# A change to a kernel

A Trainium2 kernel in raw Bass. Each change is traced through the code before it is run; then its result is given, and at the end why.

## The inputs

From the reference program:

~~~python
D_MODEL = 2048
BATCH = 1
SEQ = 512
DEPTH = 1
DEC_BATCH = 8
DEC_SEQ = 8
PAST_LEN = 4096
PAGE_SIZE = 128
N_META = 16
MIX_WIDTH = D_MODEL
GDN_HEAD_DIM = 128
GDN_HEADS = (MIX_WIDTH // 2) // GDN_HEAD_DIM
GDN_KEY_W = GDN_HEADS * GDN_HEAD_DIM
GDN_VAL_W = GDN_HEADS * GDN_HEAD_DIM
HG_HEAD_DIM = 128
HG_EXPAND = 128
HG_HEADS = (MIX_WIDTH - GDN_VAL_W) // HG_HEAD_DIM
HG_KEY_W = HG_HEADS * HG_EXPAND
HG_VAL_W = HG_HEADS * HG_HEAD_DIM
CONV_W = 4
CHUNK = 64
D_FF = 4 * D_MODEL
EPS = 1e-6
SPLIT_SIZES = (GDN_KEY_W, GDN_KEY_W, GDN_VAL_W, GDN_VAL_W, GDN_HEADS, GDN_HEADS,
               HG_KEY_W, HG_KEY_W, HG_VAL_W, HG_VAL_W)
N_IN = 2 * GDN_KEY_W + 2 * GDN_VAL_W + 2 * GDN_HEADS + 2 * HG_KEY_W + 2 * HG_VAL_W
kernel_name = "hymba_gdn_hgrn2_decoder_step"
_drawn_inputs = setup_inputs
def setup_inputs(seed: int = 0) -> dict:
    key = jax.random.key(seed)
    ks = jax.random.split(key, 20)
    f32 = jnp.float32
    nrm = lambda k, shape, s: jax.random.normal(k, shape, f32) * s
    dt = jnp.exp(jax.random.uniform(ks[9], (DEPTH, GDN_HEADS), f32)
                 * (math.log(0.1) - math.log(0.001)) + math.log(0.001))
    return {
        "x_prompt": nrm(ks[0], (BATCH, SEQ, D_MODEL), 1.0),
        "x_sample": nrm(ks[1], (DEC_BATCH, DEC_SEQ, D_MODEL), 1.0),
        "state_gdn_conv": nrm(ks[2], (DEPTH, DEC_BATCH, CONV_W - 1, 3 * GDN_KEY_W), 1.0),
        "state_gdn": nrm(ks[3], (DEPTH, DEC_BATCH, GDN_HEADS, GDN_HEAD_DIM, GDN_HEAD_DIM), 0.1),
        "state_hgrn": nrm(ks[4], (DEPTH, DEC_BATCH, HG_HEADS, HG_EXPAND, HG_HEAD_DIM), 0.5),
        "meta_tokens": nrm(ks[5], (N_META, D_MODEL), 1.0),
        "norm1_w": 1.0 + nrm(ks[6], (DEPTH, D_MODEL), 0.02),
        "w_in": nrm(ks[7], (DEPTH, D_MODEL, N_IN), D_MODEL ** -0.5),
        "conv_w": nrm(ks[8], (DEPTH, CONV_W, 3 * GDN_KEY_W), 0.5),
        "a_log": jnp.log(jax.random.uniform(ks[10], (DEPTH, GDN_HEADS), f32, 1.0, 16.0)),
        "dt_bias": dt + jnp.log(-jnp.expm1(-dt)),
        "gdn_norm_w": 1.0 + nrm(ks[11], (DEPTH, GDN_HEAD_DIM), 0.02),
        "hgrn_lb": nrm(ks[12], (DEPTH, HG_KEY_W), 0.1),
        "hgrn_norm_w": 1.0 + nrm(ks[13], (DEPTH, HG_HEAD_DIM), 0.02),
        "w_out": nrm(ks[14], (DEPTH, MIX_WIDTH, D_MODEL), MIX_WIDTH ** -0.5),
        "norm2_w": 1.0 + nrm(ks[15], (DEPTH, D_MODEL), 0.02),
        "w_up": nrm(ks[16], (DEPTH, D_MODEL, D_FF), D_MODEL ** -0.5),
        "w_down": nrm(ks[17], (DEPTH, D_FF, D_MODEL), D_FF ** -0.5),
        "final_norm_w": 1.0 + nrm(ks[18], (D_MODEL,), 0.02),
    }
def setup_inputs(seed=0):
    import zlib
    import numpy as np
    out = dict(_drawn_inputs(seed))
    spreads = {}
    factors = {'gdn_norm_w': 6.81, 'hgrn_norm_w': 6.804, 'norm2_w': 3.26, 'final_norm_w': 2.834}
    for name, (base, spread) in spreads.items():
        noise = np.random.default_rng([zlib.crc32(name.encode()), seed]).standard_normal(out[name].shape)
        drawn = base * np.exp(spread * noise) if base else spread * noise
        out[name] = __import__('jax').numpy.asarray(drawn.astype(out[name].dtype))
    for name, factor in factors.items():
        out[name] = (out[name] * factor).astype(out[name].dtype)
    return out
~~~

## The kernel

This version passes the check below. Parts that the changes do not touch are left out, as marked.

~~~python
from contextlib import ExitStack
import concourse.bass as bass
from concourse import mybir
F32 = mybir.dt.float32
F32R = mybir.dt.float32r
U8 = mybir.dt.uint8
ALU = mybir.AluOpType
ACT = mybir.ActivationFunctionType
AX = mybir.AxisListType
P = 128
D = 2048
KT = D // P
SB, ST = 8, 8
NS, NM, NP_ = SB * ST, 16, 512
T0 = NS + NM
N = T0 + NP_
HALF = N // 2
NW = 5
# ... lines 19 to 24 left out
PRE = TAPS - 1
USEQ = PRE + ST
UP0 = SB * USEQ
UW = UP0 + PRE + NM + NP_
CW = UW - PRE
# ... lines 30 to 33 left out
LEVELS = [1, 2, 4, 8, 16, 32, 64]
TN = N - NM
# ... lines 36 to 40 left out
PAIRS = UP_PAIRS + CHUNKS * KP
# ... lines 42 to 103 left out
FIRSTS = [(0, NS + 1, ST), (T0, N, 64)]
N_FIRST = sum(len(range(*r)) for r in FIRSTS)
SMALL = LEVELS[:6]
EDGE_STEPS = len(SMALL) * (3 + 2)
# ... lines 108 to 114 stand in the diff
        eng.wait_ge(steps.sem, h * steps.n + i)
    steps.done(eng.tensor_tensor(spare[:, 0:1], spare[:, 1:2], spare[:, 1:2], ALU.add), name)
class Steps:
    def __init__(self, sem, names):
        self.sem, self.names, self.n = sem, list(names), len(names)
        self.next = 0
        assert len(set(self.names)) == self.n
    def done(self, ins, name):
        assert self.names[self.next % self.n] == name, (self.names[self.next % self.n], name)
        self.next += 1
        ins.then_inc(self.sem, 1)
    def wait(self, eng, name, h):
        eng.wait_ge(self.sem, h * self.n + (self.names.index(name) + 1))
def spread(stages, first, last):
    n = len(stages)
    return {s: first + (i * (last - first)) // max(n - 1, 1) for i, s in enumerate(stages)}
# ... lines 131 to 139 stand in the diff
             **spread([f"l{b}" for b in LEVELS] + ["o", "out", "st0"], 24, 58)}
START_PE = ["turn0", "turn1", "conv_rows", "vec_rows"] + [f"turn{k}" for k in range(2, KT)] + ["rstd", "cols"]
START_ACT = ["ln", "exp", "a", "lb", "b_exp", "b_ln", "b_sig", "s_exp", "s_ln", "e_exp"]
START_DVE = ["zero", "x0", "x1", "params", "ssq0"] + [f"x{k}" for k in range(2, KT)] + ["ssum", "diag", "rstd", "lb0", "lb1", "lb2", "lb3",
             "one_lb", "dt", "clamp", "abs", "soft", "g", "b", "e_arg", "cols"]
GDN_PE = (["conv_in", "conv_out", "norms", "scores", "qs0", "ws0", "turn_v", "turn_k"] + T_STEPS[:8] + ["turn_r0"] + T_STEPS[8:]
          + ["p64", "tp64", "vn0", "o0", "st0"] + [f"{s}_{c}" for c in range(1, NW) for s in ("ws", "vn", "st", "o")]
# ... lines 147 to 157 stand in the diff
          + ["o0", "o", "osq", "oln", "oexp"])
# ... lines 159 to 165 stand in the diff
    with ctx:
        def sb(name, shape, dt=F32, stack=ctx):
            return stack.enter_context(nc.sbuf_tensor(name, shape, dt))
        def sem(name):
            return ctx.enter_context(nc.semaphore(name))
# ... lines 171 to 175 left out
        with ExitStack() as s:
            y = sb("y", [P, NW, D], stack=s)
        with ExitStack() as s:
# ... lines 179 to 186 left out
        ones = sb("ones", [P, P])
# ... lines 188 to 194 left out
        with ExitStack() as s:
# ... lines 196 to 199 left out
            ssq = sb("ssq", [P, NW, 2], stack=s)
            ssum = sb("ssum", [P, NW], stack=s)
        diag = x_tok[:, 0, 0:NW * P].rearrange("p (a b) -> p a b", a=NW)
# ... lines 203 to 208 stand in the diff
            hq, hf, hv, hz, ho = (sb(n, [P, N], stack=s) for n in ("hq", "hf", "hv", "hz", "ho"))
            last = sb("last", [P, (SB + 1) * PRE, 3], stack=s)
            hist_out = sb("hist_out", [3 * (SB + 1) * PRE, P], stack=s)
# ... lines 212 to 219 left out
            lb_tmp = sb("lb_tmp", [P, 2, HEADS], stack=s)
            conv_w = sb("conv_w_t", [P, TAPS, 3, HEADS], stack=s)
            hist_in = sb("hist_in", [3 * SB * PRE, P], stack=s)
# ... lines 223 to 228 stand in the diff
            causal = sb("causal", [P, NW, P], stack=s)
            seq_rows = sb("seq_rows", [P, SB + 1], stack=s)
            run = sb("run", [P, N], stack=s)
# ... lines 232 to 234 left out
        def at(*shape):
# ... lines 236 to 240 left out
            assert top[0] <= 12200
# ... lines 242 to 244 left out
        qkv = at(3, N)
        rs = at(2, N)
# ... lines 247 to 251 left out
        vn0 = r0T
# ... lines 253 to 255 left out
        gze = xl.rearrange("p a b -> p (a b)")[:, 0:N]
        conv_f = conv.rearrange("p a b -> p (a b)")
        gate_f = gate.rearrange("p a b -> p (a b)")
        eb, qe = (conv_f[:, i * N:i * N + N] for i in range(1, 3))
        qe_keb = tmp[:, 2 * N:2 * N + 2 * 3 * CW].rearrange("p (a n) -> p a n", a=2)
        kb, vb, keb = (gate_f[:, i * N:i * N + N] for i in range(3))
        vx = gate_f[:, 0:(SB + 1) * P].rearrange("p (a b) -> p a b", a=SB + 1)
        beta_row, b_row = (t.rearrange("p a b -> p (a b)")[:, 0:N] for t in (kdt, tT))
        go = qkv[:, 0, :]
        top[0] = 3 * CW
        hl, hb, hk = (at(N) for _ in range(3))
        hvx = at(SB + 1, P)
# ... lines 268 to 273 stand in the diff
            return part_mem[:, o:o + 2 * step].rearrange("p (a n) -> p a n", a=2)[:, :, 0:TH]
        with ExitStack() as s:
            xfin = sb("xfin", [P, KP - 1, 4, TH], stack=s)
        with ExitStack() as s:
            forms_a = sb("forms_a", [P, 3, 2, KP, TH], F32R, stack=s)
            with ExitStack() as s2:
                sq = sb("sq", [P, 2, TN], stack=s2)
# ... lines 281 to 283 left out
            with ExitStack() as s2:
# ... lines 285 to 293 left out
                stage = sb("stage", [P, FORMS + 1, TH], stack=s2)
# ... lines 295 to 313 left out
        mx = ctx.enter_context(nc.psum_tensor("mx", [P, 4, 512], F32))
# ... lines 315 to 342 left out
        s_mask = sem("masks_built")
# ... lines 344 to 390 left out
        gpe, gact, gdve, gpool = (Steps(sem("gdn_pe"), GDN_PE), Steps(sem("gdn_act"), GDN_ACT),
                                  Steps(sem("gdn_dve"), GDN_DVE), Steps(sem("gdn_pool"), GDN_POOL))
        hpe, hact, hdve = (Steps(sem("hg_pe"), HG_PE), Steps(sem("hg_act"), HG_ACT), Steps(sem("hg_dve"), HG_DVE))
# ... lines 394 to 396 left out
        dset = Steps(sem("dve_settled"), [f"l{b}" for b in SMALL[:-1]] + ["diag", "l32", "l64"])
# ... lines 398 to 404 left out
        def _(sp):
            xs, xm, xp = io["x_sample"].rearrange("b t d -> (b t) d"), io["meta_tokens"], io["x_prompt"][0]
            def load_x(q):
                cols = slice(512 * q, 512 * q + 512)
                sp.dma_start(x_tok[0:NS, 0, cols], xs[:, cols]).then_inc(s_x[q], 16)
                sp.dma_start(x_tok[NS:T0, 0, cols], xm[:, cols]).then_inc(s_x[q], 16)
                sp.dma_start(x_tok[:, 1:NW, cols], xp[:, cols].rearrange("(c p) d -> p c d", p=P)).then_inc(s_x[q], 16)
# ... lines 412 to 451 left out
            gdve.wait(sp, "last", HEADS - 1)
# ... lines 453 to 474 left out
            for i, (k0, k1) in enumerate(((4, 5), (5, KP))):
                for j in range(2):
                    rows = slice(2 * k0 + j, 2 * k1 + j - 1, 2)
                    sp.dma_start(x1_half(j, 0)[:, k0:k1, 0:NS], xT_dram[:, rows, 0:NS]).then_inc(s_xT[i], 16)
                    sp.dma_start(x1_half(j, 0)[:, k0:k1, NS:TH], xT_dram[:, rows, T0:NM + TH]).then_inc(s_xT[i], 16)
                    sp.dma_start(x1_half(j, 1)[:, k0:k1, :], xT_dram[:, rows, NM + TH:N]).then_inc(s_xT[i], 16)
# ... lines 481 to 553 left out
            for c in range(NW):
                rows = NS if c == 0 else P
                dst = ys if c == 0 else yp[c - 1]
                sp.wait_ge(s_fin_act, c + 1)
                sp.dma_start(dst[:, 0:D // 2], y[0:rows, c, 0:D // 2]).then_inc(s_out, 16)
                sp.wait_ge(s_fin_dve, c + 1)
                sp.dma_start(dst[:, D // 2:D], y[0:rows, c, D // 2:D]).then_inc(s_out, 16)
            sp.wait_ge(s_out, 32 * NW)
        @block.gpsimd
        def _(pool):
            step = [0]
            def built(ins):
                step[0] += 1
                ins.then_inc(s_mask, 1)
                pool.wait_ge(s_mask, step[0])
            def keep(ap, pattern, base, mult, op=ALU.is_ge, fill=0.0):
                built(pool.affine_select(out=ap, in_=ap, compare_op=op, fill=fill, base=base, pattern=pattern,
                                         channel_multiplier=mult))
# ... lines 572 to 580 stand in the diff
            def cols(ap, h):
                return ap[:, h * P:h * P + P]
            pool.dma_start(hist_in[:, :], cols(hist, 0)).then_inc(s_hist, 16)
            built(pool.memset(dt_bias[:, :], 0.0))
            built(pool.memset(a_exp[:, :], 0.0))
            pool.dma_start(dt_bias[HEADS:16, :], io["dt_bias"].rearrange("a n -> n a")).then_inc(s_rates, 16)
            pool.dma_start(a_exp[HEADS:16, :], io["a_log"].rearrange("a n -> n a")).then_inc(s_rates, 16)
            built(pool.memset(run[:, :], 1.0))
            built(pool.memset(seq(run)[:, :, 0:1], 0.0))
            built(pool.memset(run[:, NS:NS + 1], 0.0))
            built(pool.memset(run[:, T0:N].rearrange("p (c t) -> p c t", c=4)[:, :, 0:1], 0.0))
            built(pool.memset(causal[:, :, :], 1.0))
# ... lines 593 to 632 left out
            def hist_load(h):
                gpe.wait(pool, "conv_in", h)
                pool.dma_start(hist_in[:, :], cols(hist, h + 1)).then_inc(s_hist, 16)
# ... lines 636 to 647 left out
            def gdn_side(h, first):
                gact.wait(pool, "conv_out", h)
                settle(pool, pool_spare[:, 0:2], gset, "hist_out", h)
                pool.dma_start(cols(hist_s, h), hist_out[0:3 * SB * PRE, :]).then_inc(s_hist_out, 16)
                pool.dma_start(cols(hist_p, h), hist_out[3 * SB * PRE:, :]).then_inc(s_hist_out, 16)
                gdve.wait(pool, "at", h)
                for b in INV[:-1]:
                    if b == 2:
                        if not first:
                            gpe.wait(pool, "p32", h - 1)
# ... lines 658 to 672 left out
                pool.dma_start(mixed(h, 0), go[:, :]).then_inc(s_gmix, 16)
            def hg_side(h):
# ... lines 675 to 681 left out
                hdve.wait(pool, f"sc_{NW - 1}", h)
# ... lines 683 to 685 left out
                hdve.wait(pool, "a16", h)
# ... lines 687 to 689 left out
                hdve.wait(pool, "y", h)
                settle(pool, pool_spare[:, 2:4], hset, "y", h)
                if not (isinstance(h, int) and h == HEADS - 1):
                    pool.dma_start(mixed(h, HEADS), ho[:, :]).then_inc(s_hmix, 16)
                hdve.wait(pool, "sb", h)
# ... lines 695 to 721 left out
            for m in range(KT):
# ... lines 723 to 727 left out
                if m == 0:
                    pool.tensor_copy(sq_sum[:, :], sq[:, 0, :]).then_inc(s_sqs, 1)
                elif m < KT - 1:
                    pool.wait_ge(s_sqs, m)
                    pool.tensor_tensor(sq_sum[:, :], sq_sum[:, :], sq[:, m % 2, :], ALU.add).then_inc(s_sqs, 1)
# ... lines 733 to 774 left out
        def bank(i, a, n, rows=P):
# ... lines 776 to 787 left out
        def _(pe):
            mm = pe.matmul
# ... lines 790 to 829 left out
                if k % UK == UK - 1:
                    ins.then_inc(s_unit, 1)
            pe.wait_ge(s_mask, 1)
            def warm(n):
# ... lines 834 to 840 stand in the diff
                if k < KT:
                    turn_x(k)
                if k == 1:
                    warm(WARM_AT[k])
# ... lines 845 to 847 left out
            def spread_rstd():
                cdve.wait(pe, "diag", 0)
                cdve.wait(pe, "x15", 0)
                mm(bank(0, 0, T0), ones[:, :], diag[:, 0, 0:T0], start=True, stop=True)
# ... lines 852 to 861 stand in the diff
                cact.wait(pe, "e_exp", 0)
                for c in range(NW):
                    pe.transpose(bank(0, 16 * c, 16), win(b_rows, c), ident[0:16, 0:16])
                for c in range(NW):
                    ins = pe.transpose(bank(1, 16 * c, 16), win(bag2, c), ident[0:16, 0:16])
                cpe.done(ins, "cols")
# ... lines 868 to 873 left out
            def gdn(stage, h, first):
                W = lambda steps, name: steps.wait(pe, name, h)
                if stage in ("gates", "gates_z"):
                    pass
                elif stage == "conv_out":
                    W(gdve, "last")
                    if not first:
                        hdve.wait(pe, "sb", h - 1)
                    gpe.done(pe.transpose(bank(0, 0, P, 3 * (SB + 1) * PRE), last[:, :, :].rearrange("p q j -> p (q j)"),
                                          ident[:, :]), "conv_out")
                elif stage == "norms":
                    W(gact, "square")
# ... lines 886 to 893 stand in the diff
                    for o, right, made in ((0, kb, "kb"), (NW * P, qkv[:, 0, :], "qn")):
                        W(gdve, made)
                        for c in range(NW):
                            ins = mm(mxf[:, o + c * P:o + c * P + P], win(qkv[:, 1, :], c), win(right, c),
                                     start=True, stop=True)
                    gpe.done(ins, "scores")
                elif stage == "turn_v":
                    W(gdve, "at")
                    gpe.done(turns(0, lambda c: win(vb, c), range(1, NW)), "turn_v")
                elif stage == "turn_k":
                    W(gdve, "qkd")
                    gpe.done(turns(1, lambda c: win(qkv[:, 1, :], c), range(NW)), "turn_k")
                elif stage in ("qs0", "ws0"):
# ... lines 907 to 963 left out
                elif stage == "stb":
# ... lines 965 to 967 left out
                    for i in range(2):
                        half = slice(32 * i, 32 * i + 32)
# ... lines 970 to 975 left out
                elif stage[:2] == "vn":
                    c = int(stage[3:])
                    W(gdve, f"r_{c}")
                    gpe.done(mm(bank(1, P * (c - 1), P), tT[:, c, :], r, start=True, stop=True), stage)
                elif stage[:3] == "st_":
                    c = int(stage[3:])
                    W(gact, f"vn_{c}")
                    gpe.done(mm(bank(2, P * (c - 1), P), kdt[:, c, :], vn, start=True, stop=True), stage)
                    if c == 1:
                        W(gdve, "o0")
                    mm(bank(3, P * (c - 1), P), sc[:, (c - 1) % 2, :], win(qe, c), start=True, stop=False)
                    gpe.done(mm(bank(3, P * (c - 1), P), vn, qkd[:, c, :], start=False, stop=True), f"o_{c}")
                else:
# ... lines 989 to 995 stand in the diff
                    if next_first is not None:
                        conv_in(next_first, False)
                elif stage in ("gates", "gates_b"):
                    pass
                elif stage == "turn_v":
                    gact.wait(pe, "oln", h)
                    hpe.done(turns(0, lambda c: win(hv, c), range(NW)), "turn_v")
                elif stage == "turn_k":
                    W(hdve, "kd")
                    if next_first is not None:
                        gdve.wait(pe, "conv_in", next_first)
                    hpe.done(turns(2, lambda c: win(hkd, c), range(NW)), "turn_k")
# ... lines 1008 to 1033 left out
                elif stage == "o":
# ... lines 1035 to 1037 left out
                    for b in range(SB):
                        mm(bank(2, ST * b, ST), hstate[:, b, :], hqe[:, ST * b:ST * b + ST], start=b == 0,
                           stop=False, skip_group_check=True)
                    ins = mm(bank(2, 0, T0), hvt[:, 0, :], ha[:, 0, 0:T0], start=False, stop=True, skip_group_check=True)
                    hpe.done(ins, "o0")
                    for c in range(1, NW):
                        mm(bank(3, P * (c - 1), P), hvt[:, c, :], ha[:, c, :], start=True, stop=False)
                        ins = mm(bank(3, P * (c - 1), P), hsc[:, c - 1, :], win(hqe, c), start=False, stop=True)
                    hpe.done(ins, "o")
                elif stage == "st0":
                    for i in range(2):
                        half = slice(32 * i, 32 * i + 32)
                        ins = mm(bank(i, 0, 512), hkdt[half, 0, :], hvx[half, 4 * i:4 * i + 4, :], start=True, stop=True)
                    hpe.done(ins, "st0")
# ... lines 1052 to 1058 stand in the diff
                    gdve.wait(pe, "sc_4", h - 1)
                n_ = 3 * SB * PRE
                gpe.done(pe.transpose(bank(2, 0, n_), hist_in[:, :], ident[0:n_, 0:n_]), "conv_in")
            def mixer_at(stages, run_stage, j):
# ... lines 1063 to 1192 left out
            def turn_tiles(c, m0, m1):
                n_ = NS if c == 0 else P
                for m in range(m0, m1):
# ... lines 1196 to 1198 left out
                    rows = xfin[:, m // 2, 2 * j:2 * j + 2, :] if m < KT - 2 else z[:, (PAIRS - 1) % 2, 2 * j:2 * j + 2, :]
# ... lines 1200 to 1220 left out
        def _(act):
# ... lines 1222 to 1248 left out
            act.wait_ge(s_mask, 5)
            cdve.wait(act, "params", 0)
            def dump(n):
                q, c = n // NW, n % NW
                rows = T0 if c == 0 else P
# ... lines 1254 to 1257 left out
                A(main[1][0:rows, :, :], x_tok[0:rows, c, 1024 * q:1024 * q + 1024].rearrange("p (a n) -> p a n", a=2),
                  ACT.Square, accum_out=ssq[0:rows, c, q:q + 1]).then_inc(s_dump, 1)
# ... lines 1260 to 1276 left out
            def small():
# ... lines 1278 to 1284 left out
                cdve.wait(act, "clamp", 0)
# ... lines 1286 to 1295 left out
            def gdn(stage, h, first):
                W = lambda steps, name: steps.wait(act, name, h)
                done = gact.done
                if stage == "gates":
                    W(gdve, "conv_2")
                    if not first:
                        hdve.wait(act, "y", h - 1)
                    done(A(gate, conv, ACT.Exp, scale=-1.0), "exp")
                    W(gdve, "clamp")
                    done(A(gate, gate, ACT.Ln, bias=1.0), "ln")
                    W(gact, "ln")
                    done(A(gate, gate, ACT.Exp, scale=-1.0), "sig")
                    W(gpe, "conv_out")
                    if not first:
                        act.wait_ge(s_hist_out, h * 32)
                    done(A(hist_out[:, :], bank(0, 0, P, 3 * (SB + 1) * PRE), ACT.Copy), "conv_out")
                    act.wait_ge(s_evac, h * 8 + 5)
                    done(A(gze, gz[:, :], ACT.Exp, scale=-1.0), "zexp")
                elif stage == "gates_z":
# ... lines 1315 to 1321 stand in the diff
                    done(A(decay, decay, ACT.Exp), "decay")
                    act.wait_ge(s_rows, h * 32 + 32)
                    done(A(eb, b_row, ACT.Exp), "eb")
                elif stage == "norms":
                    W(gpe, "norms")
                    done(A(rs.rearrange("p a (b n) -> p (a b) n", b=2), mx[:, :, 0:HALF], ACT.Ln, bias=eps[:, :]), "rln")
                    W(gact, "rln")
                    done(A(rs, rs, ACT.Exp, scale=-0.5), "rexp")
                elif stage == "turn_v":
                    W(gpe, "turn_v")
                    done(A(vbt, wins(0, 4), ACT.Copy), "vt")
                elif stage == "turn_r0":
                    W(gpe, "turn_r0")
# ... lines 1335 to 1346 left out
                elif stage == "vn0":
                    W(gpe, "vn0")
                    done(A(vn0, bank(1, 384, P), ACT.Copy), "vn0")
# ... lines 1350 to 1353 left out
                elif stage[:3] == "st_":
                    c = int(stage[3:])
                    W(gpe, f"o_{c}")
                    done(A(win(go, c), bank(3, P * (c - 1), P), ACT.Copy), f"o_{c}")
# ... lines 1358 to 1364 stand in the diff
                    W(gact, "oln")
                    done(A(rs[:, 1, :], rs[:, 1, :], ACT.Exp, scale=-0.5), "oexp")
            def rows_load(h):
                for i, row in enumerate((beta_row, b_row)):
                    act.dma_start(row, rows_dram[i, h:h + 1, :].to_broadcast([P, N])).then_inc(s_rows, 16)
            def decays(b, h):
                hdve.wait(act, f"arg{b}", h)
                v = h_arg[:, (0 if b < 8 else NS if b == 8 else T0):N]
                hact.done(A(v, v, ACT.Exp), f"e{b}")
            def hg(stage, h):
                W = lambda steps, name: steps.wait(act, name, h)
                done = hact.done
# ... lines 1377 to 1403 left out
                elif stage == "turn_k":
                    decays(2, h)
                elif stage[0] == "l":
                    b = int(stage[1:])
                    if 1 < b < LEVELS[-1]:
                        decays(2 * b, h)
                elif stage == "o":
                    W(hpe, "o0")
                    done(A(ho[:, 0:T0], bank(2, 0, T0), ACT.Copy), "o0")
                    W(hpe, "o")
                    done(A(prompt(ho[:, :]), wins(3, 4), ACT.Copy), "o")
# ... lines 1415 to 1421 stand in the diff
                    W(hact, "oln")
                    done(A(hl, hl, ACT.Exp, scale=-0.5), "oexp")
            def split_hi(n):
                k = K_ORDER[n]
                if k in (7, 15):
                    src = go if k == 7 else ho
                    (gdve if k == 7 else hdve).wait(act, "y", HEADS - 1)
# ... lines 1429 to 1469 left out
            def square(m):
# ... lines 1471 to 1473 left out
                A(two(sq[:, m % 2, :]), x1_tile(m), ACT.Square).then_inc(s_sq, 1)
# ... lines 1475 to 1548 left out
            def u_square(p, n):
# ... lines 1550 to 1555 left out
                A(ub[:, p % 2, (4 if n else 0):(7 if n else 4):(2 if n else 3), :], part[:, 2 * n:2 * n + 2, :], ACT.Square).then_inc(s_sqr, 1)
            def z_finish(p, r):
# ... lines 1558 to 1561 left out
                rows = z[:, p % 2, 2 * r:2 * r + 2, :]
                A(two(zsq[:, r, :]), rows, ACT.Square).then_inc(s_zq, 1)
                act.wait_ge(s_zq, 2 * e + r + 1)
                A(rows, rows, ACT.Copy, scale=final_w[:, 2 * e + r:2 * e + r + 1]).then_inc(s_zf, 1)
# ... lines 1566 to 1670 left out
            for c in range(NW):
                rows = NS if c == 0 else P
                act.wait_ge(s_fin_pe, c + 1)
                src = mx[0:rows, 0:2, :] if c % 2 == 0 else main[0][0:rows, :, :]
                A(y[0:rows, c, 0:D // 2].rearrange("p (a n) -> p a n", a=2), src, ACT.Copy,
                  scale=fin[0:rows, c:c + 1]).then_inc(s_fin_act, 1)
        @block.vector
        def _(dve):
            dve.memset(dve_spare[:, :], 0.0)
            TT, TS, STT = dve.tensor_tensor, dve.tensor_scalar, dve.scalar_tensor_tensor
            def lo(u_, ring, base=None):
                dve.wait_ge(s_hi, u_ + 1)
                TT(w_lo[:, ring % 2], w_raw[:, ring], w_hi[:, ring % 2].bitcast(F32), ALU.subtract).then_inc(s_lo, 1)
            def first_lo(j):
                dve.wait_ge(s_hi, j + 1)
                TT(w_lo[:, j, :, 0:2 * HEADS], w_raw[:, j, :, 0:2 * HEADS], w_hi[:, j, :, 0:2 * HEADS].bitcast(F32),
                   ALU.subtract).then_inc(s_lo, 1)
            def k_lo(src, k, n_, scale=None):
                dve.wait_ge(s_k_hi, n_ + 1)
                if scale is None:
                    TT(h_lo[:, k, :], src, h_hi[:, k, :].bitcast(F32), ALU.subtract).then_inc(s_k_lo, 1)
                else:
                    STT(h_lo[:, k, :], src, scale, h_hi[:, k, :].bitcast(F32), ALU.mult, ALU.subtract).then_inc(s_k_lo, 1)
# ... lines 1694 to 1759 left out
            def small_end():
                cpe.wait(dve, "cols", 0)
                dve.tensor_copy(b_col[:, :, :], bank(0, 0, 16 * NW).rearrange("p (c n) -> p c n", c=NW))
                cdve.done(dve.tensor_copy(e_col[:, :, :], bank(1, 0, 16 * NW).rearrange("p (c n) -> p c n", c=NW)), "cols")
            def evacuate(tile, j, h):
# ... lines 1765 to 1773 left out
                TT(u[:, j, UP0 + PRE + n1:UW], p[:, 1, :], rstd[:, HALF:N], ALU.mult).then_inc(s_evac, 1)
            def convolve(j, h):
                o = conv[:, j, :]
                for t in range(TAPS):
# ... lines 1778 to 1782 left out
                    if t == 0:
                        dve.wait_ge(s_evac, h * 8 + (2 + j))
                        gdve.wait(dve, "conv_in", h)
# ... lines 1786 to 1793 left out
            def gdn(stage, h, first):
                W = lambda steps, name: steps.wait(dve, name, h)
                done = gdve.done
                if stage == "gates":
# ... lines 1798 to 1800 left out
                    for c in range(NW):
                        ins = TS(decay[:, c, :], win(b_row, c), pick(b_col[:, c, :], h + HEADS), 0.0,
                                 ALU.subtract, ALU.min)
                    done(ins, "diff")
                    W(gact, "exp")
                    done(TS(gate, gate, BIG, None, ALU.min), "clamp")
                    W(gact, "zexp")
                    done(TS(gze, gze, BIG, None, ALU.min), "zclamp")
                    W(gact, "sig")
                    s_in = lambda a, j: a[:, j, 0:UP0].rearrange("p (b t) -> p b t", b=SB)[:, :, 0:ST]
# ... lines 1811 to 1816 stand in the diff
                    W(gact, "decay")
                    done(TT(decay, decay, causal[:, :, :], ALU.mult), "dm")
                    W(gdve, "qkv")
                    done(TT(vb, qkv[:, 2, :], beta_row, ALU.mult), "vb")
                    W(gact, "rexp")
                    done(TT(qkv[:, 1, :], qkv[:, 1, :], rs[:, 1, :], ALU.mult), "kn")
                    W(gdve, "kn")
                    done(TT(kb, qkv[:, 1, :], beta_row, ALU.mult), "kb")
                    done(STT(qkv[:, 0, :], qkv[:, 0, :], float(P) ** -0.5, rs[:, 0, :], ALU.mult, ALU.mult), "qn")
                elif stage == "rows":
                    W(gact, "eb")
# ... lines 1828 to 1872 left out
                elif stage == "tp64":
                    W(gpe, "tp64")
                    o = tT[0:64, 1:, 64:P]
                    done(TT(o, o, wins(1, NW, 64)[0:64, 1:, :], ALU.subtract), "tt64")
                elif stage == "vn0":
                    W(gact, "vn0")
                    W(gpe, "scores")
                    done(TS(vx[:, SB, :], vn0, seq_rows[:, SB:SB + 1], None, ALU.mult), "vx0")
                elif stage == "st0":
                    W(gpe, "st0")
                    if not first:
                        dve.wait_ge(s_gsc_out, h * 16)
                    done(dve.tensor_copy(sc[:, 0, :], bank(2, 0, P)), "sc_0")
# ... lines 1886 to 1891 stand in the diff
                elif stage[:2] == "ws":
                    c = int(stage[3:])
                    W(gpe, stage)
                    done(TT(r, vbt[:, c - 1, :], bank(0, P * (c - 1), P), ALU.subtract), f"r_{c}")
# ... lines 1896 to 1911 left out
            def level_arg(i, h):
                b = LEVELS[i]
                if i:
                    hdve.wait(dve, f"kk{LEVELS[i - 1]}", h)
# ... lines 1916 to 1919 left out
            def level_ops(i, h):
                b = LEVELS[i]
                o = level(h_arg, b)
                hact.wait(dve, f"e{b}", h)
                if i:
                    hpe.wait(dve, f"l{LEVELS[i - 1]}", h)
# ... lines 1926 to 1964 left out
            def hg(stage, h, nxt):
# ... lines 1966 to 2015 left out
                elif stage == "diag":
                    dve.wait_ge(s_mask, MASK_STEPS + EDGE_STEPS)
                    W(hact, "eb")
                    done(TT(hqe, hq[:, :], heb, ALU.mult), "qe")
                    W(hact, "zsig")
                    done(TT(hz[:, :], hz[:, :], ho[:, :], ALU.mult), "zs")
                elif stage[0] == "l":
                    i = LEVELS.index(int(stage[1:]))
                    if i:
                        take_level(i - 1, h)
# ... lines 2026 to 2031 stand in the diff
                    done(TT(hstate[:, :, :], hstate[:, :, :], last_.to_broadcast([P, SB, P]), ALU.mult), "sb_scale")
                    W(hpe, "st0")
                    W(hdve, "sb_scale")
                    done(TT(hstate[:, :, :], hstate[:, :, :], wins(0, SB), ALU.add), "sb")
                elif stage == "out":
                    W(hact, "oexp")
                    done(STT(ho[:, :], ho[:, :], hg_w, hl, ALU.mult, ALU.mult), "y1")
                    W(hdve, "y1")
                    W(hdve, "zs")
                    done(TT(ho[:, :], ho[:, :], hz[:, :], ALU.mult), "y")
            def history(h):
                gpe.wait(dve, "conv_in", h)
# ... lines 2044 to 2052 left out
                gdve.done(dve.tensor_copy(last[:, n_:n_ + PRE, :].rearrange("p q j -> p j q"), u[:, :, UW - PRE:UW]), "last")
            def split_lo(n):
# ... lines 2055 to 2057 left out
                if k in (7, 15):
                    src = go if k == 7 else ho
                    TT(h_lo[:, k, 0:NS], src[:, 0:NS], h[:, 0:NS], ALU.subtract)
                    TT(h_lo[:, k, NS:TN], src[:, T0:N], h[:, NS:TN], ALU.subtract).then_inc(s_k_lo, 1)
                else:
                    TT(h_lo[:, k, 0:TN], h_lo[:, k, 0:TN].bitcast(F32), h, ALU.subtract).then_inc(s_k_lo, 1)
            def head(h, first):
                for j in range(16):
# ... lines 2066 to 2076 left out
                    if first and j == 0:
                        take_rstd()
                        dve.wait_ge(s_mask, MASK_STEPS)
# ... lines 2080 to 2245 left out
            def mlp_lo(p, i):
# ... lines 2247 to 2254 left out
                TT(w_lo[:, u_ % 2], src, hi_slot(u_).bitcast(F32), ALU.subtract).then_inc(s_lo, 1)
# ... lines 2256 to 2288 left out
            def u_forms(p, n):
                g = ub[:, p % 2]
                if n == 0:
                    dve.wait_ge(s_sqr, 2 * p + 2)
                    TT(g[:, 1:6:4, :], g[:, 3:7:3, :], g[:, 0:4:3, :], ALU.subtract).then_inc(s_uf, 1)
                else:
                    dve.wait_ge(s_uf, 3 * p + 1)
                    TT(g[:, 2, :], g[:, 6, :], g[:, 1, :], ALU.subtract).then_inc(s_uf, 1)
                    dve.wait_ge(s_uf, 3 * p + 2)
                    TT(g[:, 7, :], g[:, 4, :], g[:, 2, :], ALU.subtract).then_inc(s_uf, 1)
# ... lines 2299 to 2306 left out
            def step_lo(t, group):
# ... lines 2308 to 2311 left out
                TT(lo_, lo_.bitcast(F32) if t == 1 else stage[:, 4:8, :] if group else stage[:, 0:3, :],
                   f[:, :, 0, q, :].bitcast(F32), ALU.subtract).then_inc(s_flo, 1)
# ... lines 2314 to 2385 left out
            TT(sq_sum[:, :], sq_sum[:, :], sq[:, (KT - 1) % 2, :], ALU.add).then_inc(s_sqs, 1)
# ... lines 2387 to 2408 left out
            for c in range(NW):
                rows = NS if c == 0 else P
# ... lines 2411 to 2456 left out
~~~

## The check

Each version is built for the chip and then run in the instruction-level simulator with its race detector on. The run must end, and the outputs must be finite and agree with the reference within bounds. A version can fail by a data race, a semaphore race, a deadlock, NaN or inf, wrong values, a read of memory that it has not written, or a refusal by the build. The simulator fills memory that was never written with NaN and refuses most reads of bytes that still belong to an earlier tile.

## Change 1, to the kernel above

~~~diff
--- before.py
+++ after.py
@@ -108,7 +108,7 @@
 X_LAG = 4
 WARM = 18
 WARM_AT = {1: 7, 4: 11}
-MASK_STEPS = 5 + 2 + 4 + 5 + 4 + 1 + len(LEVELS) * 3 + len(SMALL) * 2 + NW
+MASK_STEPS = 6 + 2 + 4 + 5 + 4 + 1 + len(LEVELS) * 3 + len(SMALL) * 2 + NW
 def settle(eng, spare, steps, name, h):
     i = steps.names.index(name)
     if i or not isinstance(h, int) or h:
@@ -131,9 +131,9 @@
 INV = [b for b in LEVELS if b > 1]
 T_STEPS = [f"{s}{b}" for b in INV[:-1] for s in ("p", "tp")]
 BLOCKS_64 = (0, 64)
-GDN_STAGES = {"gates": 0, "conv_out": 4, "gates_z": 8, "norms": 16, "rows": 17, "scores": 21, "qs0": 23, "ws0": 24, "turn_v": 24, "turn_k": 24,
-              "p2": 25, "tp2": 26, "p4": 27, "tp4": 28, "p8": 29, "tp8": 30, "p16": 31, "tp16": 32, "turn_r0": 33,
-              "p32": 34, "tp32": 35, "p64": 37, "tp64": 38, "vn0": 39, "st0": 40,
+GDN_STAGES = {"gates": 0, "conv_out": 4, "gates_z": 8, "norms": 17, "rows": 18, "scores": 22, "qs0": 24, "ws0": 25, "turn_v": 25, "turn_k": 25,
+              "p2": 26, "tp2": 27, "p4": 28, "tp4": 29, "p8": 30, "tp8": 31, "p16": 32, "tp16": 33, "turn_r0": 34,
+              "p32": 35, "tp32": 36, "p64": 37, "tp64": 38, "vn0": 39, "st0": 40,
               "ws_1": 42, "vn_1": 44, "st_1": 45, "ws_2": 46, "vn_2": 47, "st_2": 48,
               "ws_3": 51, "vn_3": 52, "st_3": 53, "ws_4": 54, "vn_4": 55, "st_4": 56, "stb": 58, "out": 61}
 HG_STAGES = {"gates": 0, "conv_in": 5, "gates_b": 8, "turn_v": 10, "turn_k": 18, "stw": 20, "diag": 22,
@@ -147,11 +147,11 @@
           + ["stb", "out"])
 GDN_ACT = (["exp", "ln", "sig", "conv_out", "zexp", "zln", "square", "zsig", "decay", "eb", "rln", "rexp", "vt"] + [f"p{b}" for b in INV[:-2]] + ["r0", "p32", "p64", "vn0"]
            + [f"{s}_{c}" for c in range(1, NW) for s in ("vn", "o")] + ["osq", "oln", "oexp"])
-GDN_DVE = (["conv_in", "conv_0", "conv_1", "conv_2", "last", "diff", "clamp", "zclamp", "qkv", "zs", "dm", "vb", "kn",
+GDN_DVE = (["conv_in", "conv_0", "conv_1", "conv_2", "last", "diff", "clamp", "zclamp", "qkv", "sq", "sq_rest", "zs", "dm", "vb", "kn",
             "kb", "qn", "keb", "qe", "at", "qkd", "tt0", "tt1", "tr1", "o0s", "r0", "kd", "t2", "tr2", "t4", "tr4", "t8", "tr8", "t16", "tr16", "t32", "tr32", "sb_scale"]
            + ["tt64", "vx0", "sc_0", "o0"] + [f"{s}_{c}" for c in range(1, 3) for s in ("r", "sc")] + ["vx"]
            + [f"{s}_{c}" for c in range(3, NW) for s in ("r", "sc")]
-           + ["sb", "y1", "y"])
+           + ["osq", "osq_rest", "sb", "y1", "y"])
 GDN_POOL = [f"x{b}" for b in INV[:-1]]
 HG_PE = ["turn_v", "turn_k", "stw", "diag"] + [f"l{b}" for b in LEVELS] + ["o0", "o", "out", "st0"]
 HG_ACT = (["exp", "zexp", "ln", "lnlb", "sig", "zln", "zsig", "eb", "kdexp", "vt"] + [f"e{b}" for b in LEVELS]
@@ -159,7 +159,7 @@
 LEVEL_DVE = [s for i, b in enumerate(LEVELS[1:]) for s in (["diag"] * (b == 64) + [f"a{LEVELS[i]}", f"q{b}", f"kk{b}"] + ([f"arg{2 * b}"] if b < 64 else []))]
 HG_DVE = (["clamp", "zclamp", "g", "b", "k0", "k", "kdarg", "kd", "arg1", "firsts", "vx", "kdt", "kk1", "arg2", "sc_0"]
           + [f"sc_{c}" for c in range(1, NW)] + ["qe", "zs"] + LEVEL_DVE + ["a64"]
-          + ["y1", "y", "sb_scale", "sb"])
+          + ["osq", "osq_rest", "y1", "y", "sb_scale", "sb"])
 HG_POOL = ["zero", "spread"]
 def hymba_kernel(nc, io):
     ctx = ExitStack()
@@ -203,6 +203,8 @@
         with ExitStack() as s:
             part_mem = sb("part_mem", [P, 15536], stack=s)
         with ExitStack() as s:
+            tmp_r = sb("tmp_r", [P, 12200], F32R, stack=s)
+        with ExitStack() as s:
             tmp = sb("tmp", [P, 12200], stack=s)
             u = sb("u", [P, 3, UW], stack=s)
             gz = sb("gz", [P, N], stack=s)
@@ -223,6 +225,7 @@
             masks = sb("masks", [P, len(LEVELS), P], stack=s)
             pmask = sb("pmask", [P, len(SMALL), 32], U8, stack=s)
             hblk = sb("hblk", [P, NW, 64], stack=s)
+            ones_r = sb("ones_r", [P, P], F32R, stack=s)
             fmask = sb("fmask", [P, N_FIRST], U8, stack=s)
             edge = sb("edge", [P, 64], stack=s)
             hfirst = sb("hfirst", [P, N_FIRST], stack=s)
@@ -268,6 +271,10 @@
         heb, hkd, h_arg, hkk, hqe = (at(N) for _ in range(5))
         hqq = at(HALF)
         hvt, hkdt, ha, hsc = (at(NW, P) for _ in range(4))
+        q_rest, k_rest, o_rest = conv_f[:, 0:N], keb, gze
+        q_low, k_low, sq_hi, o_low, ho_hi, ho_low = (
+            tmp_r[:, o:o + n] for o, n in ((0, N), (3 * CW + 2 * N, N), (6 * CW + 3 * N, 2 * N), (6 * CW + 5 * N + 2 * NW * P, N),
+                                           (3 * CW + 5 * N + (SB + 1) * P, N), (3 * CW + 6 * N + (SB + 1) * P, N)))
         bag, bag1, bag2 = (conv_f[0:16, i * N:i * N + N] for i in range(3))
         def early_part(m):
             o, step = PART_AT[m]
@@ -572,9 +579,10 @@
             built(pool.memset(ones[:, :], 1.0))
             built(pool.memset(ident[:, :], 0.0))
             keep(ident[:, :], [[-1, P]], 0, 1, ALU.not_equal, 1.0)
+            built(pool.tensor_copy(ones_r[:, :], ones[:, :]))
             built(pool.memset(eps[:, :], EPS))
             built(pool.memset(pool_spare[:, :], 0.0))
-            assert step[0] == 5
+            assert step[0] == 6
             hist = io["state_gdn_conv"][0].rearrange("b j (t n) -> (b j t) n", t=3)
             hist_s = io["conv_sample"][0].rearrange("b j (t n) -> (b j t) n", t=3)
             hist_p = io["conv_prompt"][0].rearrange("b j (t n) -> (b j t) n", t=3)
@@ -834,7 +842,7 @@
                 for _ in range(n):
                     mm(main[0][:, 0, 0:P], ones[:, :], ones[:, :], start=True, stop=True)
             warm(WARM)
-            pe.wait_ge(s_mask, 5)
+            pe.wait_ge(s_mask, 6)
             for k in range(KT + X_LAG):
                 if k == 4:
                     warm(WARM_AT[k])
@@ -852,10 +860,11 @@
                 for c in range(1, NW):
                     ins = mm(bank(0, w0(c), P) if c < 4 else bank(1, 0, P), ones[:, :], diag[:, c, :], start=True, stop=True)
                 cpe.done(ins, "rstd")
-            def token_sums(i, src):
+            def token_sums(i, high, rest):
                 for half in range(2):
-                    ins = mm(mx[:, i + half, 0:HALF], ones[:, :], src[:, half * HALF:half * HALF + HALF],
-                             start=True, stop=True)
+                    cols = slice(half * HALF, half * HALF + HALF)
+                    mm(mx[:, i + half, 0:HALF], ones_r[:, :], high[:, cols], start=True, stop=False)
+                    ins = mm(mx[:, i + half, 0:HALF], ones_r[:, :], rest[:, cols], start=False, stop=True)
                 return ins
             def small_cols():
                 cdve.wait(pe, "b", 0)
@@ -886,8 +895,9 @@
                     W(gact, "conv_out")
                     if not first:
                         hact.wait(pe, "oln", h - 1)
-                    token_sums(0, rs[:, 0, :])
-                    gpe.done(token_sums(2, rs[:, 1, :]), "norms")
+                    W(gdve, "sq_rest")
+                    token_sums(0, sq_hi[:, 0:N], q_low)
+                    gpe.done(token_sums(2, sq_hi[:, N:2 * N], k_low), "norms")
                 elif stage == "rows":
                     pass
                 elif stage == "scores":
@@ -989,7 +999,8 @@
                     assert stage == "out"
                     W(gact, "osq")
                     W(gdve, "sb")
-                    gpe.done(token_sums(0, rs[:, 0, :]), "out")
+                    W(gdve, "osq_rest")
+                    gpe.done(token_sums(0, sq_hi[:, 0:N], o_low), "out")
             def hg(stage, h, next_first):
                 W = lambda steps, name: steps.wait(pe, name, h)
                 if stage == "conv_in":
@@ -1052,7 +1063,8 @@
                 else:
                     assert stage == "out"
                     W(hact, "osq")
-                    hpe.done(token_sums(2, h_arg), "out")
+                    W(hdve, "osq_rest")
+                    hpe.done(token_sums(2, ho_hi, ho_low), "out")
             def conv_in(h, first):
                 pe.wait_ge(s_hist, h * 16 + 16)
                 if not first:
@@ -1315,7 +1327,7 @@
                     W(gdve, "zclamp")
                     done(A(gze, gze, ACT.Ln, bias=1.0), "zln")
                     W(gdve, "qkv")
-                    done(A(rs, qkv[:, 0:2, :], ACT.Square), "square")
+                    done(A(sq_hi.rearrange("p (a n) -> p a n", a=2), qkv[:, 0:2, :], ACT.Square), "square")
                     W(gact, "zln")
                     done(A(gze, gze, ACT.Exp, scale=-1.0), "zsig")
                     W(gdve, "diff")
@@ -1358,7 +1370,7 @@
                     if c == NW - 1:
                         W(gact, f"o_{c}")
                         W(gdve, "o0")
-                        done(A(rs[:, 0, :], go, ACT.Square), "osq")
+                        done(A(sq_hi[:, 0:N], go, ACT.Square), "osq")
                 elif stage == "out":
                     W(gpe, "out")
                     done(A(halves(rs[:, 1, :]), sums(0), ACT.Ln, bias=eps[:, :], scale=1.0 / P), "oln")
@@ -1415,7 +1427,7 @@
                     if h < HEADS - 1:
                         rows_load(h + 1)
                     W(hact, "o")
-                    done(A(h_arg, ho[:, :], ACT.Square), "osq")
+                    done(A(ho_hi, ho[:, :], ACT.Square), "osq")
                 elif stage == "out":
                     W(hpe, "out")
                     done(A(halves(hl), sums(2), ACT.Ln, bias=eps[:, :], scale=1.0 / P), "oln")
@@ -1811,6 +1823,14 @@
                     for j in range(3):
                         TT(seq(qkv[:, j, :]), s_in(conv, j), s_in(gate, j), ALU.mult)
                     done(TT(qkv[:, :, NS:N], conv[:, :, UP0:CW], gate[:, :, UP0:CW], ALU.mult), "qkv")
+                    W(gdve, "qkv")
+                    TT(q_rest, qkv[:, 0, :], qkv[:, 0, :], ALU.mult)
+                    done(TT(k_rest, qkv[:, 1, :], qkv[:, 1, :], ALU.mult), "sq")
+                elif stage == "gates_z":
+                    W(gdve, "sq")
+                    W(gact, "square")
+                    TT(q_low, q_rest, sq_hi[:, 0:N].bitcast(F32), ALU.subtract)
+                    done(TT(k_low, k_rest, sq_hi[:, N:2 * N].bitcast(F32), ALU.subtract), "sq_rest")
                 elif stage == "norms":
                     W(gact, "zsig")
                     done(TT(gz[:, :], gz[:, :], gze, ALU.mult), "zs")
@@ -1886,6 +1906,12 @@
                     dve.tensor_copy(go[:, NS:T0], bank(3, NS, NM))
                     done(TT(go[:, 0:NS], go[:, 0:NS], bank(3, 0, NS), ALU.add), "o0")
                 elif stage == "stb":
+                    W(gact, "o_4")
+                    W(gpe, "tp32")
+                    done(TT(o_rest, go, go, ALU.mult), "osq")
+                    W(gdve, "osq")
+                    W(gact, "osq")
+                    done(TT(o_low, o_rest, sq_hi[:, 0:N].bitcast(F32), ALU.subtract), "osq_rest")
                     W(gpe, "stb")
                     W(gdve, "sb_scale")
                     done(TT(state[:, :, :], state[:, :, :], wins(0, SB), ALU.add), "sb")
@@ -2026,6 +2052,13 @@
                         level_ops(i, h)
                     if i == len(LEVELS) - 1:
                         take_level(i, h)
+                elif stage == "o":
+                    W(hact, "o")
+                    W(hpe, "l64")
+                    done(TT(hkk, ho[:, :], ho[:, :], ALU.mult), "osq")
+                    W(hdve, "osq")
+                    W(hact, "osq")
+                    done(TT(ho_low, hkk, ho_hi.bitcast(F32), ALU.subtract), "osq_rest")
                 elif stage == "st0":
                     W(hpe, "o")
                     last_ = seq(heb)[:, :, ST - 1:ST]
~~~

### Trace

1. The diff, in order.
 - `MASK_STEPS` starts at 6 instead of 5.
 - `GDN_STAGES` moves norms to tp32 later by one slot.
 - `GDN_DVE` gains sq, sq_rest, osq, osq_rest; `HG_DVE` gains osq, osq_rest.
 - `tmp_r` is an F32R tensor [P, 12200], opened and closed before `tmp`; `ones_r` is a new [P, P] F32R tile.
 - New views: q_rest, k_rest, o_rest, q_low, k_low, sq_hi, o_low, ho_hi, ho_low.
 - Pool builds `ones_r` and asserts step 6; PE waits for 6.
 - `token_sums` issues two F32R matmuls per half, into mx banks i and i+1.
 - PE norms, out (GDN) and out (HG) wait for the rest steps. ACT squares go to sq_hi and ho_hi. DVE computes squares and remainders in gates, gates_z, stb and HG o.

2. Does `tmp_r` cover the bytes of `tmp`? `part_mem`, `tmp_r` and `tmp` each open a fresh stack at the same base, and `tmp` is first in its stack. Both are 12200 words, so offsets agree.

3. Offsets. N = 64+16+512 = 592, UW = 619, CW = 616, 3*CW = 1848. The allocation of conv and gate is left out; `qe_keb` steps 3*CW from qe at 2N to keb, which fits conv at 0 and gate at 1848. Then qkv is 3696..5472 and rs is 5472..6656. `sq_hi` at 6*CW+3*N = 5472 with 1184 words equals rs. `q_low` 0..592 equals q_rest. `k_low` at 3032 equals keb = 1848+1184. Both remainders are computed in place.

4. HG offsets: hl 1848, hb 2440, hk 3032, hvx 3624 (1152 words), heb 4776, hkd 5368, h_arg 5960, hkk 6552. `ho_hi` at 1848+2960+1152 = 5960 equals h_arg, and `ho_low` at 6552 equals hkk. `o_low` is 7936..8528. The lines placing the tiles after rs are left out, so whether this is xl, hence `gze`, cannot be read directly; the in-place pattern of the other three suggests it.

5. Mask counts. New Pool order: ones 1, ident 2, keep 3, ones_r 4, eps 5, pool_spare 6. `act.wait_ge(s_mask, 5)` stays at 5; is eps ready? It is step 5, so yes. PE waits for 6, which covers ident and ones_r before any norms. The total grows by one and `MASK_STEPS` follows, so the DVE waits still mean the complete set.

6. Can `ones_r` be written so early? It lies past tmp, u, gz and the five H tiles, beyond word 17609 of that stack. x_tok needs 10240 words of its own stack and part_mem 15536. Its successors `causal` and `run` are written by Pool at the start too. The later-phase tensors over that area are partly left out, as is the SBUF total; growth is 512 bytes.

7. GDN square. DVE ends gates with "qkv", waits for it, writes q_rest over conv and k_rest over gate. Is ACT still reading conv or gate? DVE already waited for gact "sig", whose predecessor `exp` read conv, and the qkv multiplies are covered by the "qkv" increment. DVE gates_z waits for "sq" and gact "square", then writes q_low and k_low. Names: qkv, sq, sq_rest, zs match execution in stages 0, 8, 17.

8. Could that new wait close a cycle? ACT "square" follows zclamp and qkv, both DVE gates steps issued earlier. DVE gates already waits for zexp, which itself lies after PE conv_out. Nothing ACT needs there comes from DVE gates_z. The cycle does not form.

9. Who overwrites before PE reads? ACT `rln` writes rs only after gpe "norms", and PE norms waits for sq_rest, so the DVE read of sq_hi is covered as well. keb is written in rows, after DVE waited for rexp, which follows PE norms. vb and kb occupy gate_f 0..1184 and miss k_low. eb and qe start at conv_f N and miss q_low. The next head's convolution follows that same rexp wait on DVE.

10. GDN output. DVE stb waits for gact "o_4" and squares go. Columns 0..T0 come from DVE "o0"; is that write complete? PE at st_1 does `W(gdve, "o0")` before matmul o_1, ACT o_1 follows it, and o_4 follows o_1. The order is closed. `W(gpe, "tp32")` frees gze; the PE has by then also passed p64 and tp64, since DVE took sc_4 from st_4. Name order sc_4, osq, osq_rest, sb matches. ACT "osq" waits only for o_4 and o0, so DVE waiting for it is safe. ACT oln writes rs row 1 after PE out.

11. o_rest against the next writers: PE out waits for osq_rest and ACT oln waits for PE out, so ACT steps after oln are ordered. The next head's gate work waits for hdve "y", later on DVE.

12. HG output. Stage "o" now has a DVE body; it waits for hact "o" (ho complete, o0 earlier on the same engine) and hpe "l64" before overwriting hkk. The PE matmuls of stage o read hqe, ha, hsc, hvt and not hkk. Then it waits for osq on both sides and subtracts. DVE order a64, osq, osq_rest, y1, y agrees with o before out before st0. PE out waits for osq_rest.

13. Next head's "square" writes 5472..6656, over h_arg and part of hkk. ACT passed hdve "y" of h-1, which follows oexp, oln and PE out, so both readers are finished.

14. Operands and numbers. Every matmul operand in `token_sums` is F32R and written under an F32R name: ones_r by Pool copy, high by ACT, rest by DVE. Each half is 296 columns, 1184 bytes, inside one 2 KiB bank, and each half is its own start/stop group in its own bank. As the Trainium skill's PSUM page states, the first matmul clears the bits and overwrites and the next adds. The high part plus the rounded remainder keeps close to fp32 accuracy, and the sums feed only norm scales. A small ACT/DVE difference in the square is absorbed, since the remainder subtracts the stored high part.

15. Weighing. No printed line leaves an access unordered or a name out of order. The riskiest new access is the DVE rewrite of `gze` and `o_low`, closed by gpe "tp32", in-order sc_4, and PE out waiting for osq_rest. What remains open is the unseen tile placement and later overlays of the area holding `ones_r`. The forecast is a pass.

Verdict before the run: it passes the check (chance of passing: 80 in 100).

### Result

The version passed the check.

## Why change 1 passed

A near version read memory that it had not written, or went out of bounds:

~~~text
RuntimeError: Attempt to read data for sbuf tensor tmp (id: 28) accessed memory that's potentially conflicting with
  - tmp_r (line 168, 
~~~

From that version to this one:

~~~diff
--- before.py
+++ after.py
@@ -1830,6 +1830,6 @@
                     W(gdve, "sq")
                     W(gact, "square")
-                    TT(q_low, q_rest, rs[:, 0, :], ALU.subtract)
-                    done(TT(k_low, k_rest, rs[:, 1, :], ALU.subtract), "sq_rest")
+                    TT(q_low, q_rest, sq_hi[:, 0:N].bitcast(F32), ALU.subtract)
+                    done(TT(k_low, k_rest, sq_hi[:, N:2 * N].bitcast(F32), ALU.subtract), "sq_rest")
                 elif stage == "norms":
                     W(gact, "zsig")
@@ -1912,5 +1912,5 @@
                     W(gdve, "osq")
                     W(gact, "osq")
-                    done(TT(o_low, o_rest, rs[:, 0, :], ALU.subtract), "osq_rest")
+                    done(TT(o_low, o_rest, sq_hi[:, 0:N].bitcast(F32), ALU.subtract), "osq_rest")
                     W(gpe, "stb")
                     W(gdve, "sb_scale")
@@ -2059,5 +2059,5 @@
                     W(hdve, "osq")
                     W(hact, "osq")
-                    done(TT(ho_low, hkk, h_arg, ALU.subtract), "osq_rest")
+                    done(TT(ho_low, hkk, ho_hi.bitcast(F32), ALU.subtract), "osq_rest")
                 elif stage == "st0":
                     W(hpe, "o")
~~~

`tmp` and `tmp_r` are two tensors over the same bytes: each opens first in a fresh stack at one base and holds 12200 words. `rs` (tmp) and `sq_hi` (tmp_r) both cover words 5472 to 6656; `h_arg` and `ho_hi` both start at 5960.

The place that could break is the read-back of the rounded squares. ACT now writes them through `sq_hi` and `ho_hi`, so those bytes belong to `tmp_r` at that point. The near version subtracted `rs[:, 0, :]`, `rs[:, 1, :]` and `h_arg`, all views of `tmp`. The message says a read of `tmp` "accessed memory that's potentially conflicting with" `tmp_r`. It does not name the instruction; the first is likely the `q_low` subtraction.

This version reads `sq_hi[:, 0:N].bitcast(F32)`, `sq_hi[:, N:2 * N].bitcast(F32)` and `ho_hi.bitcast(F32)`, so each byte is read under the tensor that wrote it. The in-place inputs `q_rest`, `k_rest`, `o_rest` and `hkk` are written through `tmp` and read through `tmp` before the remainder replaces them. The deciding rule is the checker's ownership rule, shown by the message. Order is held by `W(gact, "square")`, `W(gact, "osq")`, `W(hact, "osq")`, and the PE waits for the rest steps.

On a chip. No chip run of this version is shown, and a pass in the simulator leaves that open.

The trace in hindsight. The forecast was right. No conclusion is false here, though the operand list in step 12 leaves out `hstate`, which PE stage o also reads; `hkk` is still not among the printed operands. Step 14 came nearest the deciding rule: it checked that each matmul operand is "written under an F32R name", but it did not ask under which name DVE reads the ACT result. Steps 9 and 12 closed the order of those reads, not their ownership, and step 15 named the `gze`/`o_low` rewrite as the riskiest access, which is an order question. The near version shows that ownership was the fragile point. Step 4 guessed that `o_low` lies over `xl`, hence over `gze`; steps 9 and 10 rested on left-out lines for the write of `keb` and for sc_4; step 6 left the overlays over `ones_r` open. The pass shows no fault there in the simulator.

To carry over. When a change adds a second tensor of another dtype over existing scratch bytes and moves a write to it, check that every read before the next write goes through the new tensor, bitcast if needed, and not through the old view.
